# A change to a kernel

A Trainium2 kernel in Tile for eight cores. Each change is traced through the code before it is run; then its result is given, and at the end why.

## The inputs

From the reference program:

~~~python
D_MODEL = 1024
BATCH = 1
SEQ = 512
DEPTH = 2
HEAD_DIM = 64
SB_HEADS = 8
SB_WIDTH = SB_HEADS * HEAD_DIM
CONV_CH = 512
CONV_WIDTH = 3
ATT_HEADS = 16
KV_HEADS = 4
GQA_REP = ATT_HEADS // KV_HEADS
ATT_WIDTH = ATT_HEADS * HEAD_DIM
KV_WIDTH = KV_HEADS * HEAD_DIM
IDX_HEADS = 8
IDX_DIM = 64
TOPK_MAX = 256
REL_BUCKETS = 32
REL_MAX_DIST = 128
FFN_HIDDEN = ((-(-8 * D_MODEL // 3) + 255) // 256) * 256
QBLOCK = 128
EPS = 1e-6
N_EVEN = (DEPTH + 1) // 2
N_ODD = DEPTH // 2
EVEN_IN = 3 * SB_WIDTH + 3 * CONV_CH
ODD_IN = ATT_WIDTH + 2 * KV_WIDTH + IDX_HEADS * IDX_DIM + IDX_DIM + IDX_HEADS
kernel_name = "hybrid_stickbreak_shortconv_dsa_block"
_drawn_inputs = setup_float32
def setup_float32(seed: int = 0) -> dict:
    key = jax.random.key(0)
    ks = jax.random.split(key, 14)
    f32 = jnp.float32
    nrm = lambda k, shape, fan_in: jax.random.normal(k, shape, f32) * fan_in ** -0.5
    return {
        'x': jax.random.normal(ks[0], (BATCH, SEQ, D_MODEL), f32),
        'norm_mix': 1.0 + 0.01 * jax.random.normal(ks[1], (DEPTH, D_MODEL), f32),
        'norm_ffn': 1.0 + 0.01 * jax.random.normal(ks[2], (DEPTH, D_MODEL), f32),
        'ev_w_in': nrm(ks[3], (N_EVEN, D_MODEL, EVEN_IN), D_MODEL),
        'ev_conv_w': nrm(ks[4], (N_EVEN, CONV_WIDTH, CONV_CH), CONV_WIDTH),
        'ev_w_out': nrm(ks[5], (N_EVEN, SB_WIDTH + CONV_CH, D_MODEL), SB_WIDTH + CONV_CH),
        'od_w_in': nrm(ks[6], (N_ODD, D_MODEL, ODD_IN), D_MODEL),
        'od_q_gain': 1.0 + 0.01 * jax.random.normal(ks[7], (N_ODD, HEAD_DIM), f32),
        'od_k_gain': 1.0 + 0.01 * jax.random.normal(ks[8], (N_ODD, HEAD_DIM), f32),
        'od_w_out': nrm(ks[9], (N_ODD, ATT_WIDTH, D_MODEL), ATT_WIDTH),
        'rel_bias': 0.5 * jax.random.normal(ks[10], (REL_BUCKETS, ATT_HEADS), f32),
        'ffn_w_gate': nrm(ks[11], (DEPTH, D_MODEL, FFN_HIDDEN), D_MODEL),
        'ffn_w_up': nrm(ks[12], (DEPTH, D_MODEL, FFN_HIDDEN), D_MODEL),
        'ffn_w_down': nrm(ks[13], (DEPTH, FFN_HIDDEN, D_MODEL), FFN_HIDDEN),
    }
def setup_float32(seed=0):
    import zlib
    import numpy as np
    out = dict(_drawn_inputs(seed))
    spreads = {}
    factors = {'norm_mix': 3.191,
     'norm_ffn': 12.887,
     'od_q_gain': 48.44,
     'od_k_gain': 54.881,
     'rel_bias': 8.0}
    for name, (base, spread) in spreads.items():
        noise = np.random.default_rng([zlib.crc32(name.encode()), seed]).standard_normal(out[name].shape)
        drawn = base * np.exp(spread * noise) if base else spread * noise
        out[name] = __import__('jax').numpy.asarray(drawn.astype(out[name].dtype))
    for name, factor in factors.items():
        out[name] = (out[name] * factor).astype(out[name].dtype)
    return out
def setup_inputs():
    return {k: jnp.asarray(v).astype(jnp.bfloat16) for k, v in setup_float32(0).items()}
~~~

## The kernel

This version passes the check below. Parts that the changes do not touch are left out, as marked.

~~~python
import math
import numpy as np
import ml_dtypes
from contextlib import ExitStack
import concourse.bass as bass
from concourse import mybir
AF = mybir.ActivationFunctionType
ALU = mybir.AluOpType
AX = mybir.AxisListType
BF = mybir.dt.bfloat16
F16 = mybir.dt.float16
F32 = mybir.dt.float32
G = [list(range(8))]
CORE = ("core_a", "core_b", "hbm")
NEG = -1.0e30
EPS = 1e-6
ROUNDS = 7
HEADS = [(gp * 8 + r, gp * 8 + 4 + r) for gp in range(2) for r in range(4)]
LNEXP = "natural_log_exp_and_others"
def input_shard_spec():
    return {
        "ev_conv_w": (None, None, CORE),
        "ffn_w_gate": (None, None, CORE),
        "ffn_w_up": (None, None, CORE),
        "ffn_w_down": (None, CORE, None),
    }
def _bucket_of(dist):
    d = np.maximum(dist, 1).astype(np.float32)
    large = 16 + (np.log(d / np.float32(16)) / np.float32(math.log(8.0)) * np.float32(16)).astype(np.int32)
    large = np.minimum(large, 31)
    return np.where(dist < 16, dist, large)
def _consts():
    i = np.arange(128)
    same = (i[:, None] % 64) == (i[None, :] % 64)
    block = ((i[:, None] // 64) == (i[None, :] // 64))
    ones = np.ones((128, 128))
# ... lines 37 to 52 left out
    same = ((i[:, None] % 64) == (i[None, :] % 64)).astype(float)
# ... lines 54 to 64 left out
def kernel(tc, ins, outs):
# ... lines 66 to 77 left out
    with es:
        W = es.enter_context(tc.sbuf_pool(name="w", bufs=1))
        A = es.enter_context(tc.sbuf_pool(name="a", bufs=1))
        P = es.enter_context(tc.psum_pool(name="p", bufs=1))
        D = es.enter_context(tc.tile_pool(name="d", bufs=1, space=bass.MemoryType.DRAM))
        pid = nc.sync.partition_id()
        def ps(tag, shape=None, dt=F32):
            return P.tile(shape or [128, 512], dt, name="ps_" + tag, tag=tag)
        def sb(name, shape, dt=BF, tag=None):
            return A.tile(shape, dt, name=name, tag=tag or name)
        def fit(name, tag, cap, shape, dt=BF):
            t = A.tile([128, cap], dt, name=name, tag=tag)
            n = math.prod(shape[1:])
            ap = t[0:shape[0], 0:n]
            if len(shape) == 3:
                ap = ap.rearrange("p (a b) -> p a b", a=shape[1])
            elif len(shape) == 4:
                ap = ap.rearrange("p (a b c) -> p a b c", a=shape[1], b=shape[2])
            return ap
        pin = tc.keep_in_program_order
        def pin_pool():
            sends = [i for i in nc.cur_bb.bb.instructions if "RemoteDMA" in type(i).__name__]
            if len(sends) > 1:
                tc.add_manual_dep(sends[-1], sends[-2].name,
                                  mybir.DependencyInfo(mybir.DependencyClass.NoSync, mybir.DependencyReason.DATA), reason="send order")
        def coll(o, i, **kw):
            with tc.collective(replica_groups=G, shared_outs=[o], sems=1) as cc:
                inc = cc.remote_dma_broadcast_einops(o, i, remote_sem=cc.sems[0], **kw)
                cc.wait_inc(cc.sems[0], inc, acquire=[o])
        tc.keep_in_program_order(nc.scalar.preload_act_table_set(LNEXP))
        xn = [fit(f"xn{i}", f"og{i}", 1024, [128, 1024]) for i in range(4)]
        ident_t = W.tile([128, 128], BF, name="ident")
        nc.gpsimd.dma_start(out=ident_t[:], in_=ident_d[:, :])
        ident = ident_t[:]
        gsrc = W.tile([32, 128], BF, name="gsrc")
# ... lines 113 to 116 left out
        w0 = W.tile([128, 4096], BF, name="w0", tag="bias")[:, 0:3072].rearrange("p (k s c) -> p k s c", k=8, s=6)
        win = ins["ev_w_in"]
        for slot, sec in ((0, 0), (1, 3), (2, 1), (3, 4), (4, 2), (5, 5)):
# ... lines 120 to 122 left out
        C = W.tile([128, 2304], BF, name="C")
        nc.sync.dma_start(out=C[:, 0:384], in_=cst_d[:, 0:384])
        tri, m8, cmask, ones, block, anti, pairT, same, pairn = (C[:, 128 * k:128 * (k + 1)] for k in range(9))
        carry = C[:, 2176:2304]
        sel = C[:, 1152:2176].rearrange("p (h c m) -> p h c m", h=2, c=4)
        cw = W.tile([128, 3], BF, name="cw")
        xo = A.tile([128, 1024], BF, name="xo", tag="qs")[0:64]
# ... lines 130 to 132 left out
        wo0 = W.tile([128, 8, 1024], BF, name="wo0", tag="wo")
# ... lines 134 to 137 left out
        wg = W.tile([128, 8, 384], BF, name="wg")
        wu = W.tile([128, 8, 384], BF, name="wu")
        wd = W.tile([128, 3, 1024], BF, name="wd")
# ... lines 141 to 143 left out
        def load_up(l, ks=range(4)):
            for k in ks:
                for t_, nm in ((wg, "ffn_w_gate"), (wu, "ffn_w_up")):
                    nc.sync.dma_start(out=t_[:, 2 * k:2 * k + 2, 0:352], in_=ins[nm][l, k * 256:(k + 1) * 256, :].rearrange("(k p) c -> p k c", p=128))
        def load_down(l):
            for k in range(2):
                nc.sync.dma_start(out=wd[:, k, :], in_=ins["ffn_w_down"][l, k * 128:(k + 1) * 128, :])
            nc.sync.dma_start(out=wd[0:96, 2, :], in_=ins["ffn_w_down"][l, 256:352, :])
        load_up(0, (0,))
        cstf = W.tile([128, 258 + 3 * ROUNDS], F32, name="cstf")
        cm = W.tile([64, 512], BF, name="cm")
        qkg = W.tile([128, 2], BF, name="qkg")
        rb = W.tile([32, 16], BF, name="rb")
        oh = W.tile([32, 512], BF, name="oh")
# ... lines 158 to 161 left out
        w1 = W.tile([128, 8, 2120], BF, name="w1")
        wid = W.tile([128, 8, 2, 64], BF, name="wid")
        gate_d = D.tile([8, 64], BF, name="gate_d")
        def after(n, ap):
            g = nc.sync.dma_start(out=gate_d[n:n + 1, 0:ap.shape[1]], in_=ap)
            return tc.issue_after(g.ins)
        epsb = W.tile([128, 1], F32, name="epsb")
        nc.vector.memset(epsb[:], EPS)
        warm = W.tile([128, 512], BF, name="warm")
        nc.vector.memset(warm[:], 0.0)
        def warmup(n, lhsT=None, rhs=None, tag="t1"):
            pw_ = ps(tag)
            for _ in range(n):
                nc.tensor.matmul(pw_[:] if lhsT is None else pw_[0:lhsT.shape[1], :], lhsT if lhsT is not None else warm[:, 0:128], rhs if rhs is not None else warm[:], start=True, stop=True)
        mm = lambda *a, **k: pin(nc.tensor.matmul(*a, **k))
        act = lambda *a, **k: pin(nc.scalar.activation(*a, **k))
        dve = nc.vector
        ss = A.tile([128, 4], F32, name="ss")
        lnv = A.tile([128, 4], F32, name="lnv")
        rs = A.tile([128, 4], F32, name="rs")
        ptb = [[ps("z%d" % (2 * h + k), [128, 4, 256], BF) for k in range(2)] for h in range(2)]
        xTh = [A.tile([128, 8, 256], BF, name=f"xT{h}", tag=("xT", "xTb")[h]) for h in range(2)]
        pw0 = ps("t1")
        def square(t, eng):
            junk = sb("junk%d" % (t % 2), [128, 1024], BF, tag=("hl", "hr")[t % 2])
            if eng == 0:
                act(junk[:], xn[t][:], AF.Square, accum_out=ss[:, t:t + 1])
            else:
                pin(dve.scalar_tensor_tensor(out=junk[:], in0=xn[t][:], scalar=1.0, in1=xn[t][:],
                                             op0=ALU.mult, op1=ALU.mult, accum_out=ss[:, t:t + 1]))
        def fill0(n):
            for _ in range(n):
                mm(pw0[:], warm[:, 0:128], warm[:], start=True, stop=True)
        def turn_x(t):
            h, o = divmod(t, 2)
            for kt in range(8):
                pin(nc.tensor.transpose(ptb[h][kt // 4][:, kt % 4, o * 128:(o + 1) * 128], xn[t][:, kt * 128:(kt + 1) * 128], ident))
        def copy_x(h, kt, eng):
            src, g = ptb[h][kt // 4][:, kt % 4, :], gT[:, kt:kt + 1]
            if eng == 0:
                act(xTh[h][:, kt, :], src, AF.Copy, scale=g)
            else:
                pin(dve.tensor_scalar_mul(xTh[h][:, kt, :], src, g))
# ... lines 205 to 208 left out
        gT = W.tile([128, 32], F32, name="gT")
# ... lines 210 to 212 left out
        rhi = A.tile([128, 4], BF, name="rhi")
        rlo = A.tile([128, 4], BF, name="rlo")
        R = sb("R", [128, 512], F32, tag="x1")
        half = lambda h: slice(256 * h, 256 * h + 256)
        def row_scale(h):
            c_ = slice(2 * h, 2 * h + 2)
            act(lnv[:, c_], ss[:, c_], AF.Ln, bias=epsb[:], scale=1.0 / 1024)
            act(rs[:, c_], lnv[:, c_], AF.Exp, scale=-0.5)
        def split_scale(h):
            c_ = slice(2 * h, 2 * h + 2)
            pin(dve.tensor_copy(rhi[:, c_], rs[:, c_]))
            pin(dve.tensor_tensor(out=rlo[:, c_], in0=rs[:, c_], in1=rhi[:, c_], op=ALU.subtract))
        def spread_scale(h):
            pR = ps("z0", [128, 256])
            for t in range(2):
                for k, r_ in enumerate((rhi, rlo)):
                    mm(pR[:, t * 128:(t + 1) * 128], r_[:, 2 * h + t:2 * h + t + 1].to_broadcast([128, 128]), ident, start=k == 0, stop=k == 1)
            return pR
        kts = (4, 5, 6, 7, 0, 1, 2, 3)
        def proj(pp, slots, h, part=slice(0, 8)):
            for kt in kts[part]:
                mm(pp, w0[:, kt, slots, :], xTh[h][:, kt, :], start=kt == kts[0], stop=kt == kts[-1])
# ... lines 235 to 237 left out
        for kt in range(8):
# ... lines 239 to 241 left out
        for kt in (4, 5, 6, 7):
            copy_x(1, kt, 1)
        split_scale(0)
        for kt in (0, 1, 2, 3):
# ... lines 246 to 259 left out
        AT = A.tile([128, 512], BF, name="AT")
        BT = A.tile([128, 512], BF, name="BT")
        CV = A.tile([128, 512], BF, name="CV", tag="catR")
        gg = A.tile([128, 512], BF, name="gg")
        yy = fit("yy", "fsum0", 512, [128, 512], F32)
        cwf = A.tile([128, 3], F32, name="cwf")
        h_ = slice(64, 128)
        def scaled(dst, src, h):
            pin(dve.tensor_tensor(out=dst[:, half(h)], in0=src[:], in1=R[:, half(h)], op=ALU.mult))
        def gate(h):
            pin(dve.tensor_tensor(out=gg[h_, half(h)], in0=BT[h_, half(h)], in1=CV[h_, half(h)], op=ALU.mult))
        def conv0(h):
            if h:
                act(yy[h_, half(h)], gg[h_, half(h)], AF.Copy, scale=cwf[h_, 2:3])
            else:
                pin(dve.tensor_scalar_mul(yy[h_, half(h)], gg[h_, half(h)], cwf[h_, 2:3]))
        def conv(h, eng):
            a, b = 256 * h, 256 * h + 256
            for k in (1, 2):
                a_ = max(a, k)
                pin(dve.scalar_tensor_tensor(out=yy[h_, a_:b], in0=gg[h_, a_ - k:b - k], scalar=cwf[h_, 2 - k:3 - k], in1=yy[h_, a_:b], op0=ALU.mult, op1=ALU.add))
            pin(eng.tensor_tensor(out=cat4[h_, 2 * h:2 * h + 2], in0=own(AT[h_])[:, 2 * h:2 * h + 2], in1=own(yy[h_])[:, 2 * h:2 * h + 2], op=ALU.mult))
        cat = A.tile([128, 512], BF, name="cat")
# ... lines 283 to 317 left out
        for b in (3, 2, 1, 0):
            if b == 0:
# ... lines 320 to 322 left out
                vS0 = A.tile([128, 4, 64], BF, name="vS0")
# ... lines 324 to 337 left out
        for _ in range(3):
            mm(pw1[:], warm[:, 0:128], warm[:], start=True, stop=True)
        act(cat4[0:64], own(pO[:]), AF.Copy)
        pxo = ps("t0", [128, 8, 64], BF)
        for kt in range(8):
            pin(nc.tensor.transpose(pxo[:, kt, :], xo[:, kt * 128:(kt + 1) * 128], ident[0:64, 0:64]))
        xoT = A.tile([128, 8, 64], BF, name="xoT")
        pin(dve.tensor_copy(xoT[:], pxo[:]))
        ebf = W.tile([16, 1024], BF, name="ebf")
        eps_ = ps("t1", [16, 512])
        mm(eps_[:], rb[:], oh[:], start=True, stop=True)
        nc.gpsimd.memset(ebf[:, 512:1024], NEG)
        ed = D.tile([16, 1024], BF, name="ed")
        pin(dve.tensor_copy(ebf[:, 0:512], eps_[:]))
        catR = A.tile([128, 8, 64], BF, name="catR")
        coll(catR[:], cat[:].rearrange("p (s f) -> p s f", s=8), rearrange="R p S f -> S p R f")
        with after(0, catR[0:1, 0, 0:16]):
            load_up(0, (1, 2, 3))
            nc.sync.dma_start(out=cstf[:], in_=cstf_d[:, :])
            for hf in range(2):
                nc.sync.dma_start(out=qkg[hf * 64:(hf + 1) * 64, 0:1], in_=ins["od_q_gain"].rearrange("o d -> d o"))
                nc.sync.dma_start(out=qkg[hf * 64:(hf + 1) * 64, 1:2], in_=ins["od_k_gain"].rearrange("o d -> d o"))
            for c in range(4):
                nc.sync.dma_start(out=cm[16 * c:16 * c + 16, :], in_=causal_d[bass.ds(pid * 16 + 128 * c, 16), :])
        warmup(3, lhsT=cat[:, 0:128], tag="t0")
        def count(rows):
            return len(range(64)[rows])
        class Norm:
            def __init__(self, gcol, name):
                self.gcol, self.name = gcol, name
                self.pn = ps("t1", [128, 64])
                self.xg = sb("xg", [128, 8, 64], F32)
                self.sq = sb("sq", [128, 8, 64], BF)
            def feed(self, xt, kts=(0, 8), rows=slice(0, 64), mm=True, gain=True):
                (a, b) = kts
                pin(nc.scalar.activation(self.sq[:, a:b, rows], xt[:, a:b, rows], AF.Square))
                if mm:
                    self.sums(kts, rows)
                if gain:
                    self.gain(xt, kts, rows)
            def gain(self, xt, kts=(0, 8), rows=slice(0, 64)):
                (a, b) = kts
                pin(nc.vector.tensor_tensor(out=self.xg[:, a:b, rows], in0=xt[:, a:b, rows],
                                            in1=gT[:, self.gcol + a:self.gcol + b].unsqueeze(2).to_broadcast([128, b - a, rows.stop - rows.start]), op=ALU.mult))
            def sums(self, kts, rows):
                for kt in range(*kts):
                    self.last = nc.tensor.matmul(self.pn[:, rows], ones, self.sq[:, kt, rows], start=kt == 0, stop=kt == 7, skip_group_check=True)
                    pin(self.last)
            def rstd(self):
                l_ = sb("nl", [128, 64], F32)
                self.r = sb("nr", [128, 64], F32)
                nc.scalar.activation(l_[:], self.pn[:], AF.Ln, bias=epsb[:], scale=1.0 / 1024)
                nc.scalar.activation(self.r[:], l_[:], AF.Exp, scale=-0.5)
            def apply(self, h, kts=(0, 8), rows=slice(0, 64)):
                (a, b) = kts
                nc.vector.tensor_tensor(out=h, in0=self.xg[:, a:b, rows],
                                        in1=self.r[:, rows].unsqueeze(1).to_broadcast([128, b - a, count(rows)]), op=ALU.mult)
        def out_proj(w_, a_, tags, xres, xout, nm):
            for hf, cs in enumerate(((0, 6), (6, 8))):
                po = ps(tags[hf], [128, cs[1] - cs[0], 64])
                for ct in range(*cs):
                    for c in range(8):
                        nc.tensor.matmul(po[:, ct - cs[0], :], w_[:, c, ct * 128:(ct + 1) * 128], a_[:, c, :], start=c == 0, stop=c == 7)
                pin(nc.vector.tensor_tensor(out=xout[:, cs[0]:cs[1], :], in0=po[:], in1=xres[:, cs[0]:cs[1], :], op=ALU.add))
                nm.feed(xout, kts=cs, gain=False)
            nm.gain(xout)
        x1 = A.tile([128, 8, 64], F32, name="x1")
        nm = Norm(16, "h0")
        out_proj(wo0, catR, ("b0", "b1"), xoT, x1, nm)
        def ffn(RC, l, nm, more, back, steps, sems, outs_):
            NR = len(RC)
# ... lines 409 to 412 left out
            hs, halls = [], []
            for i, rows in enumerate(RC):
                h = fit(f"hs{l}_{i}", f"hs{i}", 160, [128, 8, count(rows)])
                nm.apply(h[:], rows=rows)
                hs.append(h)
                halls.append(fit(f"hall{l}_{i}", f"hall{i}", 1280, [128, 8, 8 * count(rows)]))
            if l == 0:
                with after(6, hs[-1][0:1, 0, 0:12]):
                    load_down(0)
            with tc.collective(replica_groups=G, shared_outs=[t[:] for t in halls] + outs_, sems=NR + sems) as cc:
                for i in range(NR):
                    inc = cc.remote_dma_broadcast_einops(halls[i][:], hs[i][:].rearrange("p k f -> p (k f)"), remote_sem=cc.sems[i], repeat="R p f -> S p R f")
                    cc.wait_inc(cc.sems[i], inc, acquire=[halls[i][:]])
                warmup(3, lhsT=hs[0][:].rearrange("p k f -> p (k f)")[:, 0:64], tag="t0")
                more(cc, halls)
                hds = {}
                def front(i):
# ... lines 430 to 432 left out
                    for m in range(3):
                        for pp, w_ in ((pg, wg), (pu, wu)):
                            for kt in range(8):
                                pin(nc.tensor.matmul(pp[:, m, :], w_[:, kt, m * 128:(m + 1) * 128], halls[i][:, :, kt * n:(kt + 1) * n], start=kt == 0, stop=kt == 7))
                    sg = fit(f"sgl{l}_{i}", f"sg{i % 2}", 480, [128, 3, 8 * n], F32)
                    pin(nc.scalar.activation(sg[:], pg[:], AF.Silu))
                    hd = fit(f"hid{l}_{i}", f"hid{i % 2}", 480, [128, 3, 8 * n])
                    pin(nc.vector.tensor_tensor(out=hd[:], in0=pu[:], in1=sg[:], op=ALU.mult))
                    hds[i] = hd
                for step, i in steps:
                    if step == "front":
                        front(i)
                    elif step == "back":
                        back(cc, i, hds[i])
                    else:
                        step(cc, i)
        def down(part, hd, n, tags, act_only=False):
            per = 1024 // (8 * n) // 2
            per = min(per, 8 // len(tags)) if len(tags) > 2 else per
            ct = k = 0
            while ct < 8:
# ... lines 454 to 459 left out
                if k % 2 == 0 or act_only:
                    cp = nc.scalar.activation(dst, src, AF.Copy)
                else:
                    cp = nc.vector.tensor_copy(dst, src)
                pin(cp)
                ct, k = c1, k + 1
        x2 = A.tile([128, 8, 64], F32, name="x2")
        RC0 = (slice(0, 12), slice(12, 32), slice(32, 52), slice(52, 64))
        NR = len(RC0)
        recs = [fit(f"rec0_{i}", f"rec{i}", 1280, [128, 8, 8 * count(r)]) for i, r in enumerate(RC0)]
        nm1 = []
        def more0(cc, halls):
            pass
        bias = W.tile([128, 4096], BF, name="bias", tag="bias")[:].rearrange("p (k c) -> p k c", k=8)
        def back0(cc, i, hd):
            n = count(RC0[i])
            if i == 0:
                with after(1, hd[0:1, 0, 0:12]):
                    for k in range(4):
                        nc.sync.dma_start(out=w1[:, 2 * k:2 * k + 2, 1536:2120], in_=w1v[:, 2 * k:2 * k + 2, 1536:2120])
                    for d2 in range(2):
                        nc.sync.dma_start(out=wid[:, :, d2, :], in_=w1v[:, :, 2048:2112])
                    nc.sync.dma_start(out=ed[:], in_=ebf[:])
            part = fit(f"part0_{i}", f"part{i}", 1280, [128, 8, 8, n])
            down(lambda c, d, pd: (part[:, :, c:d, :], pd[:].rearrange("p c (s f) -> p s c f", s=8)), hd, n,
                 ("b0", "b1", "z0", "z3") if i == NR - 1 else ("z2", "z3"))
            if i != 2:
                with after((2, 4, 0, 5)[i], part[0:1, 0, 7 if i else 0, 0:12]):
                    if i == 0:
                        for k in range(4):
                            nc.sync.dma_start(out=w1[:, 2 * k:2 * k + 2, 1024:1536], in_=w1v[:, 2 * k:2 * k + 2, 1024:1536])
                    for k in ((0, 1), (2, 3), (), (4, 5, 6, 7))[i]:
                        nc.sync.dma_start(out=w1[:, k, 0:1024], in_=w1v[:, k, 0:1024])
            inc = cc.remote_dma_broadcast_einops(recs[i][:], part[:].rearrange("p s c f -> p s (c f)"), remote_sem=cc.sems[NR + i], rearrange="R p S f -> S p R f")
            cc.wait_inc(cc.sems[NR + i], inc, acquire=[recs[i][:]])
            pin_pool()
            if i == NR - 1:
                tc.keep_in_program_order(nc.scalar.preload_act_table_set(LNEXP))
        def total0(cc, i):
            rows = RC0[i]
            n = count(rows)
            if not nm1:
                nm1.append(Norm(8, "h1"))
            if i < 2:
                psum = fit(f"fsum{i}", f"fsum{i}", (512, 160)[i], [128, 8, n], F32)
                pin(nc.vector.tensor_reduce(out=psum[:].rearrange("p c f -> p (c f)"), in_=recs[i][:].rearrange("p s f -> p f s"), op=ALU.add, axis=AX.X))
            else:
                psum = ps(("t0", "z1")[i - 2], [128, 8, n])
                for s in range(8):
                    pin(nc.tensor.matmul(psum[:], ident, recs[i][:, s, :], start=s == 0, stop=s == 7))
            pin(nc.vector.tensor_tensor(out=x2[:, :, rows], in0=psum[:], in1=x1[:, :, rows], op=ALU.add))
            nm1[0].feed(x2, rows=rows, mm=False, gain=i == 0)
            if i == NR - 1:
                nm1[0].gain(x2, rows=slice(RC0[1].start, 64))
        def sums0(cc, i):
            nm1[0].sums((0, 8), slice(RC0[1].start, 64) if i else RC0[0])
        def fill(n):
            def f(cc, tag):
                wps = ps(tag)
                for _ in range(n):
                    pin(nc.tensor.matmul(wps[:], warm[:, 0:128], warm[:], start=True, stop=True))
            return f
        ffn(RC0, 0, nm, more0, back0,
            [("front", 0), ("front", 1), ("back", 0), ("front", 2), ("back", 1), (total0, 0), ("front", 3), (sums0, 0), ("back", 2), ("back", 3),
             (fill(3), "z2"), (total0, 1), (total0, 2), (total0, 3), (sums0, 1)],
            NR, [t[:] for t in recs])
        nm = nm1[0]
        nm.rstd()
        with tc.issue_after(nm.last.ins):
            warmup(3, tag="b0")
        h1 = A.tile([128, 8, 64], BF, name="h1")
        for hf in range(2):
            nm.apply(h1[:, 4 * hf:4 * hf + 4, :], kts=(4 * hf, 4 * hf + 4))
        qi = A.tile([128, 4, 128], BF, name="qi")
        qb = A.tile([128, 8, 128], BF, name="qb")
        nc.gpsimd.memset(qi[:], 0.0)
        nc.gpsimd.memset(qb[:], 0.0)
        gq = W.tile([128, 2], F32, name="gq")
        kiT = A.tile([128, 64], BF, name="kiT")
        kiA = A.tile([128, 8, 64], BF, name="kiA")
        kA = fit("kA", "xT", 4096, [128, 8, 128])
        vD = D.tile([8, 64, 256], BF, name="vD")
        vS = A.tile([128, 4, 256], BF, name="vS")
        kn = A.tile([128, 128], BF, name="kn")
        kc = A.tile([128, 128], F32, name="kc")
        vO = A.tile([64, 256], BF, name="vO")
        wsel = A.tile([128, 4], F32, name="wsel")
        dwt = A.tile([128, 4, 128], BF, name="dwt")
        dwn = A.tile([128, 4, 128], BF, name="dwn")
        hsq = sb("hsq", [128, 512], BF)
        hl = sb("hl", [128, 512], F32)
        hr = sb("hr", [128, 512], F32)
        qs = sb("qs", [128, 512], F32)
        rmx = A.tile([128, 1], F32, name="rmx")
        thr = A.tile([128, ROUNDS, 2], F32, name="thr")
        rg = A.tile([128, 1], F32, name="rg")
        offs = A.tile([128, ROUNDS * 3], F32, name="offs")
        base = A.tile([128, 2], F32, name="base")
        klim = A.tile([128, 2], F32, name="klim")
        nc.gpsimd.memset(klim[:, 0:1], 384.0)
        nc.gpsimd.memset(klim[:, 1:2], 256.0)
        pre = A.tile([128, ROUNDS, 2], F32, name="pre")
        cnt = A.tile([128, ROUNDS, 2], F32, name="cnt")
        cnd = A.tile([128, ROUNDS, 2], BF, name="cnd")
        at = A.tile([128, 8, 64], BF, name="at")
        nmx = A.tile([128, 8], F32, name="nmx")
        mm = lambda *a, **k: pin(nc.tensor.matmul(*a, **k))
        act = lambda *a, **k: pin(nc.scalar.activation(*a, **k))
        dve = nc.vector
        def dummies(n, tag):
            pw_ = ps(tag) if isinstance(tag, str) else tag
            for _ in range(n):
                mm(pw_[:], warm[:, 0:128], warm[:], start=True, stop=True)
        with tc.collective(replica_groups=G, shared_outs=[kiA[:], kA[:], vD[:]], sems=3) as cc:
            pk = ps("z0", [128, 64])
            for kt in range(8):
                mm(pk[:], wid[:, kt, :, :], h1[:, kt, :], start=kt == 0, stop=kt == 7)
            act(kiT[:], pk[:], AF.Copy)
            inc = cc.remote_dma_broadcast_einops(kiA[:], kiT[:], remote_sem=cc.sems[0], repeat="R p f -> S p R f")
            cc.wait_inc(cc.sems[0], inc, acquire=[kiA[:]])
            with after(3, kiA[0:1, 0, 0:16]):
                wo1 = W.tile([128, 8, 1024], BF, name="wo1", tag="wo")
                for h2 in range(2):
                    for q4 in range(2):
                        r0 = HEADS[4 * q4][h2] * 64
                        for q2 in range(2):
                            nc.sync.dma_start(out=wo1[h2 * 64:(h2 + 1) * 64, 4 * q4 + 2 * q2:4 * q4 + 2 * q2 + 2, :],
                                              in_=ins["od_w_out"][0, r0 + q2 * 128:r0 + (q2 + 1) * 128, :].rearrange("(c p) n -> p c n", p=64))
                for gp in range(2):
                    for h in range(8):
                        ew = bass.AP(ed[:].tensor, (gp * 8 + h) * 1024, [[1, 16], [128, 4], [1, 624]])
                        nc.sync.dma_start(out=bias[16 * h:16 * h + 16, 4 * gp:4 * gp + 4, :], in_=ew[:, :, bass.ds(112 - pid * 16, 512)])
            pw = ps("z1", [128, 8])
            for h2 in range(2):
                for kt in range(8):
                    mm(pw[h2 * 64:h2 * 64 + 64, :], h1[:, kt, :], w1[:, kt, 2112:2120], start=kt == 0, stop=kt == 7)
            pqi = [ps("t0", [128, 2, 64]), ps("z2", [128, 2, 64])]
            for hp in range(4):
                for kt in range(8):
                    mm(pqi[hp // 2][:, hp % 2, :], w1[:, kt, 1536 + hp * 128:1536 + (hp + 1) * 128], h1[:, kt, :], start=kt == 0, stop=kt == 7)
            sc_ = 1.0 / math.sqrt(64 * 8)
            pwv = pw[:].rearrange("p (a b) -> p a b", b=2)
            pin(dve.tensor_scalar_mul(wsel[0:64, :], pwv[0:64, :, 0], sc_))
            pin(dve.tensor_scalar_mul(wsel[64:128, :], pwv[64:128, :, 1], sc_))
            for s in (slice(0, 64), slice(64, 128)):
                act(qi[s, 0:2, s], pqi[0][s], AF.Copy)
            for hp in range(4):
                pin(dve.tensor_scalar_mul(dwn[:, hp, :], pairn, wsel[:, hp:hp + 1]))
                pin(nc.gpsimd.tensor_scalar(out=dwt[:, hp, :], in0=same, scalar1=wsel[:, hp:hp + 1], scalar2=None, op0=ALU.mult))
            for s in (slice(0, 64), slice(64, 128)):
                pin(dve.tensor_copy(qi[s, 2:4, s], pqi[1][s]))
            pin(dve.tensor_scalar_mul(gq[:, 0:1], qkg[:, 0:1], 0.125))
            pin(dve.tensor_tensor(out=gq[:, 1:2], in0=gq[:, 0:1], in1=qkg[:, 1:2], op=ALU.mult))
            psn, psc = ps("t1", [128, 512]), ps("b1", [128, 512])
            sca = fit("sca", "xTb", 2048, [128, 1024])[:].bitcast(F32)
            pq = ps("b0", [128, 512])
            groups = [(j, h2) for j in range(8) for h2 in range(2)]
            def q_proj(n):
                for _ in range(min(n, len(groups))):
                    j, h2 = groups.pop(0)
                    c0 = HEADS[j][h2] * 64
                    for kt in range(8):
                        mm(pq[h2 * 64:h2 * 64 + 64, j * 64:(j + 1) * 64], w1[:, kt, c0:c0 + 64], h1[:, kt, :], start=kt == 0, stop=kt == 7)
            rls = []
            for hp in range(4):
                pdt = ps(("z0", "z1", "z2", "t0")[hp])
                mm(pdt[:], qi[:, hp, :], kiA[:].rearrange("p r (c f) -> p c r f", c=4), start=True, stop=True)
                rl = fit("rl%d" % hp, "og%d" % hp, 1024, [128, 512])
                if hp % 2 == 0:
                    act(rl[:], pdt[:], AF.Relu)
                else:
                    pin(dve.tensor_scalar_max(rl[:], pdt[:], 0.0))
                rls.append(rl)
            def score(p_, w_, hp, first=False):
                return mm(p_[:], w_[:, hp, :], rls[hp][:], start=first, stop=hp == 3, skip_group_check=True)
            for hp in range(4):
                score(psn, dwn, hp, hp == 0)
            pin(dve.reduce_max(out=rmx[:], in_=psn[:], axis=AX.X))
            mm(psc[:], pairT[0:64, :], cm[:], start=True, stop=False, skip_group_check=True)
            for hp in range(4):
                score(psc, dwt, hp)
            act(sca, psc[:], AF.Copy)
            prg = ps("t1", [128, 2])
            mm(prg[:, 0:1], cstf[:, 0:128], rmx[:], start=True, stop=True)
            mm(prg[:, 1:2], cstf[:, 128:256], rmx[:], start=True, stop=True)
            pin(dve.tensor_copy(rg[:], prg[:, 0:1]))
            pin(dve.scalar_tensor_tensor(out=thr[:, 0, :], in0=cstf[:, 256:258], scalar=rg[:], in1=prg[:, 1:2].to_broadcast([128, 2]), op0=ALU.mult, op1=ALU.add))
            pkk = ps("z1", [128, 128])
            for g in range(2):
# ... lines 649 to 652 left out
            def bias_mm(c, gps_, tag):
                w = 128 * (c + 1)
                pl = lgp[c] = ps(tag, [128, len(gps_), w])
                flat = pl[:].rearrange("p a b -> p (a b)")
                if len(gps_) > 1:
                    mm(flat, warm[:, 0:128], warm[:, 0:2 * w], start=True, stop=False, skip_group_check=True)
                for k, gp in enumerate(gps_):
                    lg[c, gp] = pl[:, k, :]
                    mm(lg[c, gp], anti, bias[:, 4 * gp + 3 - c, 0:w], start=len(gps_) == 1, stop=False, skip_group_check=True)
            def qk_mm(c, gps_):
                for gp in gps_:
                    mm(lg[c, gp], qb[:, 4 * gp + c, :], kA[:, :, gp * 64:(gp + 1) * 64].rearrange("p r (c f) -> p c r f", c=4)[:, 0:c + 1],
                       start=False, stop=c == 0, skip_group_check=True)
            def mask_mm(c, gps_, m, last):
                w = 128 * (c + 1)
                for gp in gps_:
                    mm(lg[c, gp][:, 0:min(w, 256)], sel[:, 1, c, :], m[:, 0:min(w, 256)], start=False, stop=last, skip_group_check=True)
                    if w > 256:
                        mm(lg[c, gp][:, 256:w], sel[:, 0, c, :], m[:, 0:w - 256], start=False, stop=last, skip_group_check=True)
            psk = []
            def cut_scores(h):
                if h == 0:
                    psk.append(ps("t0", [128, 256]))
                s, c_ = slice(64 * h, 64 * h + 64), slice(256 - 256 * h, 512 - 256 * h)
                mm(psk[0][s, :], pairT[0:64, s], cm[:, c_], start=True, stop=False, skip_group_check=True)
                for hp in range(4):
                    mm(psk[0][s, :], dwt[:, hp, s], rls[hp][:, c_], start=False, stop=hp == 3, skip_group_check=True)
            jd = sb("jd", [128, 512], BF, tag="AT")
            ja = sb("ja", [128, 512], BF, tag="BT")
            stp = lambda r: offs[:, 2 * ROUNDS + r:1 + 2 * ROUNDS + r]
            pnn = ps("t1", [128, ROUNDS])
            for r in range(ROUNDS):
                act(ja[:], sca, AF.Sign, scale=-1.0, bias=thr[:, r, 1:2], accum_out=cnt[:, r, 1:2])
                pin(dve.tensor_scalar(out=jd[:], in0=psc[:], scalar1=thr[:, r, 0:1], scalar2=None, op0=ALU.is_lt, op1=ALU.add, accum_out=cnt[:, r, 0:1]))
                if r == 0:
                    pin(dve.tensor_scalar_mul(offs[:], cstf[:, 258:258 + 3 * ROUNDS], rg[:]))
                pin(dve.tensor_tensor(out=cnd[:, r, :], in0=cnt[:, r, :], in1=klim[:], op=ALU.is_le))
                mm(pnn[:, r:r + 1], same, cnd[:, r, 0:1], start=True, stop=False, skip_group_check=True)
                mm(pnn[:, r:r + 1], same, cnd[:, r, 1:2], start=False, stop=True, skip_group_check=True)
                pin(dve.tensor_scalar_add(pre[:, r, :], offs[:, 2 * r:2 + 2 * r], thr[:, r, 0:1]))
                if r == 2:
                    pin(dve.scalar_tensor_tensor(out=kn[:], in0=kc[:], scalar=gq[:, 1:2], in1=hr[:, 0:128], op0=ALU.mult, op1=ALU.mult))
                if r + 1 < ROUNDS:
                    pin(dve.scalar_tensor_tensor(out=thr[:, r + 1, :], in0=pnn[:, r:r + 1].to_broadcast([128, 2]), scalar=stp(r), in1=pre[:, r, :], op0=ALU.mult, op1=ALU.add))
                if r == 0:
                    act(kc[:], pkk[:], AF.Copy)
                    act(hsq[:, 0:128], kc[:], AF.Square)
                    q_proj(3)
# ... lines 701 to 703 left out
                elif r == 1:
                    q_proj(4)
                    act(hl[:, 0:128], psk_[:], AF.Ln, bias=epsb[:], scale=1.0 / 64)
                    act(hr[:, 0:128], hl[:, 0:128], AF.Exp, scale=-0.5)
                elif r == 2:
                    inc = cc.remote_dma_broadcast_einops(kA, kn[:], remote_sem=cc.sems[1], repeat="R p f -> S p R f")
                    pin_pool()
                    cc.wait_inc(cc.sems[1], inc, acquire=[kA])
                    act(hsq[:], pq[:], AF.Square)
                    act(qs[:, 0:256], pq[:, 0:256], AF.Copy)
                    pss = ps("z2", [128, 512])
                    mm(pss[:], block, hsq[:], start=True, stop=True)
                    pv = ps("z1", [64, 256])
                    for kt in range(8):
                        mm(pv[:], h1[:, kt, :], w1[:, kt, 1280:1536], start=kt == 0, stop=kt == 7)
                elif r == 3:
                    act(hl[:], pss[:], AF.Ln, bias=epsb[:], scale=1.0 / 64)
                    cut_scores(0)
                    dummies(1, "z0")
                elif r == 4:
                    act(hr[:], hl[:], AF.Exp, scale=-0.5)
                    act(qs[:, 256:512], pq[:, 256:512], AF.Copy)
                    for gp in range(2):
                        for h2 in range(2):
                            s = slice(h2 * 64, h2 * 64 + 64)
                            v4 = lambda ap: ap[s, gp * 256:(gp + 1) * 256].rearrange("p (r c f) -> p c r f", r=4, c=4)
                            pin(nc.gpsimd.tensor_tensor(out=qb[s, gp * 4:gp * 4 + 4, s].rearrange("p c (r f) -> p c r f", r=4), in0=v4(qs), in1=v4(hr), op=ALU.mult))
                    cut_scores(1)
                    dummies(1, "z0")
                elif r == 5:
                    act(vO[:], pv[:], AF.Copy)
                    inc = cc.remote_dma_broadcast_einops(vD[:], vO[:], remote_sem=cc.sems[2], repeat="R p f -> S R p f")
                    pin_pool()
                    cc.wait_inc(cc.sems[2], inc, acquire=[vD[:]])
                    for q in range(8):
                        vload = nc.sync.dma_start(out=vS[16 * q:16 * q + 16, :, :], in_=vD[q].rearrange("(c f) n -> f c n", c=4))
                    bias_mm(3, (0,), "z0")
                    bias_mm(2, (0,), "z2")
                    bias_mm(3, (1,), "z1")
                    bias_mm(2, (1,), "b0")
            pin(dve.scalar_tensor_tensor(out=base[:], in0=pnn[:, ROUNDS - 1:ROUNDS].to_broadcast([128, 2]), scalar=stp(ROUNDS - 1), in1=pre[:, ROUNDS - 1, :], op0=ALU.mult, op1=ALU.add))
        with tc.issue_after(vload.ins):
            load_up(1)
            load_down(1)
        qk_mm(3, (0,))
        qk_mm(2, (0,))
        qk_mm(3, (1,))
        qk_mm(2, (1,))
        lo_, hi_ = base[:, 0:1], base[:, 1:2]
        psk = psk[0]
        ul = sb("ul", [128, 256], BF)
        ee = sb("ee", [128, 256], BF)
        cu = sb("cu", [128, 256], F16)
        vv = sb("vv", [128, 256], BF)
        cts = A.tile([128, 2], F32, name="cts")
        ctb = A.tile([128, 2], BF, name="ctb")
        room = A.tile([128, 1], F32, name="room")
        prm = ps("t1", [128, 1])
        pin(dve.tensor_scalar(out=ul[:], in0=psk[:], scalar1=lo_, scalar2=None, op0=ALU.is_lt, op1=ALU.add, accum_out=cts[:, 0:1]))
        pin(dve.scalar_tensor_tensor(out=ee[:], in0=psk[:], scalar=hi_, in1=ul[:], op0=ALU.is_lt, op1=ALU.subtract, accum_out=cts[:, 1:2]))
        act(ctb[:], cts[:], AF.Copy)
        mask_mm(3, (0, 1), ul, False)
        mask_mm(2, (0,), ul, False)
        mm(prm[:], same, ctb[:, 0:1], start=True, stop=False, skip_group_check=True)
        mm(prm[:], carry, ctb[:, 1:2], start=False, stop=True, skip_group_check=True)
        mask_mm(2, (1,), ul, False)
        pin(dve.tensor_tensor_scan(out=cu[:, ::-1], data0=ee[:, ::-1], data1=warm[:, 0:256], initial=0.0, op0=ALU.add, op1=ALU.add))
        pin(dve.tensor_scalar(out=room[:], in0=prm[:], scalar1=-1.0, scalar2=384.0, op0=ALU.mult, op1=ALU.add))
        pin(dve.scalar_tensor_tensor(out=vv[:], in0=cu[:], scalar=room[:], in1=ee[:], op0=ALU.is_le, op1=ALU.mult))
        bias_mm(1, (0, 1), "z3")
        mask_mm(3, (0, 1), vv, True)
        mask_mm(2, (0, 1), vv, True)
        qk_mm(1, (0, 1))
        prs, pts, pat = {}, {}, [ps("b1", [128, 2, 4, 64]), None]
        def r_max(c):
            if c < 2:
                pair = lgp[c][:]
                pin(dve.tensor_reduce(out=nmx[:, 2 * c:2 * c + 2], in_=pair, op=ALU.max, axis=AX.X, negate=True))
            else:
                for gp in range(2):
                    q = 2 * c + gp
                    pin(dve.reduce_max(out=nmx[:, q:q + 1], in_=lg[c, gp], axis=AX.X, negate=True))
        def expo(c, gp):
            q, w = 2 * c + gp, 128 * (c + 1)
            prs[q] = fit(f"pr{q}", ("part", "rec")[gp] + str(c), 1280, [128, w])
            act(prs[q], lg[c, gp], AF.Exp, bias=nmx[:, q:q + 1])
        def turn(c, gp, tag):
            q, n = 2 * c + gp, c + 1
            pts[q] = ps(tag, [128, n, 128], BF)
            for kt in range(n):
                pin(nc.tensor.transpose(pts[q][:, kt, :], prs[q][:, kt * 128:(kt + 1) * 128], ident))
        def apply_v(c, gp, on_act):
            q, n = 2 * c + gp, c + 1
            prT = A.tile([128, n, 128], BF, name=f"prT{q}", tag="prT%d" % (order.index((c, gp)) % 4))
            if on_act:
                act(prT[:], pts[q][:], AF.Copy)
            else:
                pin(dve.tensor_copy(prT[:], pts[q][:]))
            for h2 in range(2):
                s = slice(h2 * 64, h2 * 64 + 64)
                g = 2 * gp + h2
                for d in range(2):
                    for kt in range(n):
                        mm(pat[d][s, gp, :, 16 * c:16 * c + 16], ones[:, 0:64] if d else vS[:, kt, g * 64:(g + 1) * 64], prT[:, kt, s],
                           start=kt == 0, stop=kt == n - 1, skip_group_check=True)
        order = [(3, 0), (3, 1), (2, 0), (2, 1), (1, 0), (1, 1), (0, 0), (0, 1)]
        lden = fit("lden", "hl", 512, [128, 8, 64], F32)
        rden = fit("rden", "hr", 512, [128, 8, 64], F32)
        flat8 = lambda t, rows: t[:].rearrange("p a b c -> p (a b) c")[:, :, rows]
        def inverse(rows):
            act(lden[:, :, rows], flat8(pat[1], rows), AF.Ln)
            act(rden[:, :, rows], lden[:, :, rows], AF.Exp, scale=-1.0)
        def settle(rows):
            pin(dve.tensor_tensor(out=at[:, :, rows], in0=flat8(pat[0], rows), in1=rden[:, :, rows], op=ALU.mult))
        for k in range(len(order) + 3):
            if k < 8:
                if k % 2 == 0:
                    r_max(order[k][0])
                expo(*order[k])
            if k == 1:
                pat[1] = ps("z0", [128, 2, 4, 64])
            if 1 <= k <= 8:
                turn(*order[k - 1], ("t1", "z1", "z2")[(k - 1) % 3])
            if k >= 3:
                apply_v(*order[k - 3], on_act=k - 3 == 4)
            if k == 0:
                mask_mm(1, (0, 1), ul, False)
                mask_mm(1, (0, 1), vv, True)
                bias_mm(0, (0, 1), "t0")
                qk_mm(0, (0, 1))
            if k == 8:
                inverse(slice(16, 64))
        dummies(3, "t0")
        inverse(slice(0, 16))
        settle(slice(16, 64))
        settle(slice(0, 16))
        x3 = A.tile([128, 8, 64], F32, name="x3", tag="x1")
        nm = Norm(24, "h2")
        out_proj(wo1, at, ("z1", "z2"), x2, x3, nm)
        x3b = A.tile([128, 8, 64], BF, name="x3b")
        x3r = A.tile([128, 8, 64], BF, name="x3r")
        RC1 = (slice(0, 16), slice(16, 32), slice(32, 48), slice(48, 64, 2), slice(49, 64, 2))
        NR1 = len(RC1)
        recf = [fit(f"recf{i}", f"rec{i}", 1280, [128, 8, 8 * count(r)]) for i, r in enumerate(RC1)]
        outg = [fit(f"outg{i}", f"og{i}", 1024, [8 * count(r), 8, 128]) for i, r in enumerate(RC1)]
        lastp, outd = [], {}
        def more1(cc, halls):
            nc.vector.tensor_copy(x3b[:], x3[:])
            inc = cc.remote_dma_broadcast_einops(x3r[:], x3b[:], remote_sem=cc.sems[3 * NR1], rearrange="R p S f -> S p R f")
            pin_pool()
            cc.wait_inc(cc.sems[3 * NR1], inc, acquire=[x3r[:]])
        def back1(cc, i, hd):
            n = count(RC1[i])
            part = fit(f"part1_{i}", f"part{i}", 1280, [128, 8, 8 * n])
            lastp[:] = [part]
            if i in (1, 2):
                for q in ((2,), (3, 4))[i - 1]:
                    x3c[q] = A.tile([128, 8 * count(RC1[q])], BF, name=f"x3c{q}")
                    pin(nc.vector.tensor_copy(x3c[q][:].rearrange("p (r f) -> p r f", r=8), x3r[:, :, RC1[q]]))
            down(lambda c, d, pd: (part[:, c:d, :], pd[:]), hd, n,
                 ("z2", "z0", "z1", "b0") if i == NR1 - 1 else ("z3", "z2"), act_only=i in (1, 2, 3))
            inc = cc.remote_dma_broadcast_einops(recf[i][:], part[:], remote_sem=cc.sems[NR1 + i], rearrange="R p S f -> S p R f")
            cc.wait_inc(cc.sems[NR1 + i], inc, acquire=[recf[i][:]])
            pin_pool()
        tots, x3c = {}, {}
        def total1(cc, i):
            n = count(RC1[i])
            fs = A.tile([128, 8 * n], F32, name=f"fsm{i}")
            tots[i] = A.tile([128, 8 * n], BF, name=f"tot{i}")
            pin(nc.vector.tensor_reduce(out=fs[:], in_=recf[i][:].rearrange("p s f -> p f s"), op=ALU.add, axis=AX.X))
            pin(nc.vector.tensor_tensor(out=tots[i][:].rearrange("p (r f) -> p r f", r=8), in0=fs[:].rearrange("p (r f) -> p r f", r=8), in1=x3r[:, :, RC1[i]], op=ALU.add))
        def fin1(cc, i):
            n = count(RC1[i])
            pf = ps(("t0", "t1")[i % 2], [8 * n, 128])
            if i in tots:
                pin(nc.tensor.matmul(pf[:], tots[i][:], ident, start=True, stop=True))
            else:
                pin(nc.tensor.matmul(pf[:], x3c[i][:], ident, start=True, stop=False))
                for s in range(8):
                    pin(nc.tensor.matmul(pf[:], recf[i][:, s, :], ident, start=False, stop=s == 7))
            fo = A.tile([8 * n, 128], BF, name=f"fo{i}")
            if i == 1:
                pin(nc.scalar.activation(fo[:], pf[:], AF.Copy))
            else:
                pin(nc.vector.tensor_copy(fo[:], pf[:]))
            inc = cc.remote_dma_broadcast_einops(outg[i][:], fo[:], remote_sem=cc.sems[2 * NR1 + i], repeat="R p f -> S p R f")
            cc.wait_inc(cc.sems[2 * NR1 + i], inc, acquire=[outg[i][:]])
            pin_pool()
            c, step = RC1[i].start // 16, RC1[i].step or 1
            dst = out[0, 128 * c:128 * c + 128, :].rearrange("(p g) n -> g p n", g=step)[RC1[i].start % 16]
            outd[i] = lambda: nc.sync.dma_start(out=dst, in_=outg[i][:].rearrange("p s c -> p (s c)"))
            if i != 1:
                outd[i]()
        def store1(cc, i):
            with after(7, lastp[0][0:1, 4, 0:16]):
                outd[i]()
# ... lines 900 to 904 left out
~~~

## The check

Each version is built for the chip and then run in the instruction-level simulator with its race detector on. The run must end, and the outputs must be finite and agree with the reference within bounds. A version can fail by a data race, a semaphore race, a deadlock, NaN or inf, wrong values, a read of memory that it has not written, or a refusal by the build. The simulator fills memory that was never written with NaN and refuses most reads of bytes that still belong to an earlier tile. Tile gives a tile its slot at its first write; tiles of one tag take their slots in the order in which the code first writes them, while other ready work may be reordered; a deadlock over slots is found when the kernel is built. The race detector takes semaphore waits and drains, with what follows from them, as order. Queue order serves between TensorE's matmuls and transposes, except in the row-tile case below; on another engine it does not order a compute instruction's write after an earlier compute instruction's read, whatever the distance. It also counts as data races, when nothing orders them, two engines on one PSUM bank and 32-partition quadrant, reads included; two matmuls from different row tiles of one tiling mode into one bank and quadrant; and two Pool instructions in which different Q7 cores both read or both write the same 16 partitions, the cores being counted from each operand's start partition. A wait on an engine's compute instruction covers its earlier compute instructions. Most reads of SBUF or PSUM bytes last written under another tensor's name are refused, padding included.

## Change 1, to the kernel above

~~~diff
--- before.py
+++ after.py
@@ -539,7 +539,9 @@
         kiA = A.tile([128, 8, 64], BF, name="kiA")
         kA = fit("kA", "xT", 4096, [128, 8, 128])
         vD = D.tile([8, 64, 256], BF, name="vD")
-        vS = A.tile([128, 4, 256], BF, name="vS")
+        vS = fit("vS", "part3", 2048, [128, 4, 512])
+        vS5 = vS.rearrange("p c (g d) -> p c g d", g=4)
+        nc.gpsimd.memset(vS5[:, :, :, 64:128], 1.0)
         kn = A.tile([128, 128], BF, name="kn")
         kc = A.tile([128, 128], F32, name="kc")
         vO = A.tile([64, 256], BF, name="vO")
@@ -736,7 +738,7 @@
                     pin_pool()
                     cc.wait_inc(cc.sems[2], inc, acquire=[vD[:]])
                     for q in range(8):
-                        vload = nc.sync.dma_start(out=vS[16 * q:16 * q + 16, :, :], in_=vD[q].rearrange("(c f) n -> f c n", c=4))
+                        vload = nc.sync.dma_start(out=vS5[16 * q:16 * q + 16, :, :, 0:64], in_=vD[q].rearrange("(c f) (g d) -> f c g d", c=4, g=4))
                     bias_mm(3, (0,), "z0")
                     bias_mm(2, (0,), "z2")
                     bias_mm(3, (1,), "z1")
@@ -800,21 +802,22 @@
             else:
                 pin(dve.tensor_copy(prT[:], pts[q][:]))
             for h2 in range(2):
-                s = slice(h2 * 64, h2 * 64 + 64)
-                g = 2 * gp + h2
-                for d in range(2):
-                    for kt in range(n):
-                        mm(pat[d][s, gp, :, 16 * c:16 * c + 16], ones[:, 0:64] if d else vS[:, kt, g * 64:(g + 1) * 64], prT[:, kt, s],
-                           start=kt == 0, stop=kt == n - 1, skip_group_check=True)
+                v0 = 256 * gp + 64 * h2
+                for kt in range(n):
+                    mm(pat[h2][:, gp, :, 16 * c:16 * c + 16], vS[:, kt, v0:v0 + 128], prT[:, kt, h2 * 64:h2 * 64 + 64],
+                       start=kt == 0, stop=kt == n - 1, skip_group_check=True)
         order = [(3, 0), (3, 1), (2, 0), (2, 1), (1, 0), (1, 1), (0, 0), (0, 1)]
         lden = fit("lden", "hl", 512, [128, 8, 64], F32)
         rden = fit("rden", "hr", 512, [128, 8, 64], F32)
         flat8 = lambda t, rows: t[:].rearrange("p a b c -> p (a b) c")[:, :, rows]
         def inverse(rows):
-            act(lden[:, :, rows], flat8(pat[1], rows), AF.Ln)
+            for h2 in range(2):
+                act(lden[64 * h2:64 * h2 + 64, :, rows], flat8(pat[h2], rows)[64 - 64 * h2:128 - 64 * h2], AF.Ln)
             act(rden[:, :, rows], lden[:, :, rows], AF.Exp, scale=-1.0)
         def settle(rows):
-            pin(dve.tensor_tensor(out=at[:, :, rows], in0=flat8(pat[0], rows), in1=rden[:, :, rows], op=ALU.mult))
+            for h2 in range(2):
+                s = slice(64 * h2, 64 * h2 + 64)
+                pin(dve.tensor_tensor(out=at[s, :, rows], in0=flat8(pat[h2], rows)[s], in1=rden[s, :, rows], op=ALU.mult))
         for k in range(len(order) + 3):
             if k < 8:
                 if k % 2 == 0:
~~~

### Trace

1. The diff, hunk by hunk.
- Hunk 1: `vS` changes from its own SBUF tile [128,4,256] to `fit("vS", "part3", 2048, [128, 4, 512])`, in pool A under tag `part3`. `vS5` is its (g d) view with d = 128, and a gpsimd memset writes 1.0 to d 64:128.
- Hunk 2: the eight `vload` DMAs write d 0:64 of `vS5` from `vD`, split (g d).
- Hunk 3: `apply_v` issues one [128,128] x [128,64] matmul per kt and h2 into `pat[h2]` (banks b1 and z0), with weights `vS[:, kt, v0:v0+128]`. `inverse` takes two `Ln` calls with partition halves swapped, and `settle` takes two products.

2. Layout of the new `vS`. Each kt row holds four blocks of 128: values in 0:64, ones in 64:128. In `v0 = 256 * gp + 64 * h2`, gp=0 h2=0 gives columns 0:128, values of g 0 then ones. gp=0 h2=1 gives 64:192, the ones of g 0 then the values of g 1. gp=1 h2=1 gives 320:448, the ones of g 2 then the values of g 3; the end 448 is within 512. So `pat[0]` has numerators on partitions 0:64 and sums on 64:128, and `pat[1]` the reverse.

3. Do `inverse` and `settle` pick the right halves? For h2=0, `flat8(pat[0], rows)[64:128]` goes to `lden[0:64]`; for h2=1, `flat8(pat[1], rows)[0:64]` goes to `lden[64:128]`. `settle` multiplies `pat[0][0:64]` and `pat[1][64:128]` by the matching `rden` halves. The values agree with the old meaning. Each VectorE product takes one PSUM input and one SBUF input, which is legal, and the `Ln` is an ACT read of PSUM starting at partition 64 or 0, quadrant starts.

4. Accumulation flags. `start=kt == 0` clears the bank's has_written bits on all four quadrants, but not its data, as the Trainium skill's PSUM page states. For c=3 the kt runs 0, 1, 2, 3, and this group ends before the next begins in that bank, since `mm` pins the order. For h2=1 the other bank is used. For c=0, kt=0 is both start and stop. Finished columns keep their data, so this closes.

5. DMA shapes. The destination `vS5[16q:16q+16, :, :, 0:64]` is [16,4,4,64]; the source `vD[q]` is [64,256], rearranged to f=16, c=4, g=4, d=64. They agree. The memset bytes (d 64:128) and the DMA bytes (d 0:64) are disjoint, and between them cover every column that the weights read, under the name `vS`. No NaN arises there.

6. Space. Tag `part3` grows from 1280 to 2048 elements, 2560 to 4096 bytes per partition. The old `vS` tile of 2048 bytes goes. The net is 512 bytes fewer, so capacity is no concern.

7. Who else holds tag `part3`? Pool A is `bufs=1`, so the tag has one slot.
- `part0_3`, from `fit(f"part0_{i}", f"part{i}", ...)` with i=3, in the first ffn. Its last accessor is the send for i=3, which does not depend on `vS`. The memset of `vS` waits for it and then takes the slot.
- `pr6`. `prs[q] = fit(f"pr{q}", ("part", "rec")[gp] + str(c), 1280, [128, w])` with c=3, gp=0 gives q=6 and tag `"part" + "3"`.
- `part1_3`, in the second ffn.

8. Can `pr6` get the slot while `vS` is live? Order of first writes under `part3`: `part0_3`, `vS` (the memset, before the attention collective), `pr6` (the Exp in `expo(3, 0)`), `part1_3`. A tile's slot is released only after all its accessors. The accessors of `vS` are the memset, the eight DMAs, and the matmuls of `apply_v`.

9. The final loop by hand.
- k=0: `order[0]` is (3,0), so `expo(3, 0)` writes `pr6`. It needs the `part3` slot, hence the release of `vS`.
- k=1: `turn(3, 0, "t1")` transposes `pr6` into `pts[6]`.
- k=3: `apply_v(3, 0)` copies `pts[6]` to `prT6`, then issues matmuls with `vS[:, kt, 0:128]`. This is the first PE read of `vS`.
- k=5, a middle trip: `apply_v(2, 0)` reads `vS` again.
- k=10, the last: `apply_v(0, 1)` reads `vS`, its last accessor.

The release of `vS` therefore waits for matmuls at k=3 to 10. The k=3 matmuls need `prT6`, which needs `pts[6]`, which needs `pr6`, which needs the release of `vS`. The cycle is closed.

10. Does something break it? Is `vS` perhaps written later than `pr6`? No: its memset stands before `pr6`, and tiles of one tag are first written in code order. Is there a second slot? No, `bufs=1`. Does `fit` reuse one tile? No, it calls `A.tile` each time, so `pr6` is a new tile. Reordering of ready work cannot help, because the dependence runs through data. Previously `vS` had its own tag, and `pr6` waited only for `part0_3`.

11. The other reused tags: c=2 gives `part2`, c=1 `part1`, c=0 `part0`, and gp=1 gives `rec0` to `rec3`. None of them holds `vS`, so only `part3` collides. Left-out lines (`down`, `front`, `fin1`) have no part in this cycle.

12. Weighing. Layout, flags, halves, shapes and space all hold. The one fault is that `pr6` and the still needed `vS` share the single `part3` slot, on every schedule, and it is met when the kernel is scheduled during the build, before any value is computed. The forecast is a slot deadlock.

Verdict before the run: it deadlocks (chance of passing: 2 in 100).

### Result

The version deadlocked.

~~~text
concourse.bass_interp.DeadlockException: Deadlock detected!
Tile pr6_1511 (needed by I-1512, InstActivation from kernel.py::569) is waiting for a slot of tag 'part3' of pool 'a' (bufs=1); all of that tag's slots are held by vS_1024.
If the tiles on a line above must be live at the same time, raise bufs= for their tag or give some of them another tag.
Core 0, ins I-1524, InstActivation from kernel.py::569 deadlocked waiting for instruction I-1512, InstActivation from kernel.py::569 to start in instruction I-1524
Core 0, ins I-1527, InstMatmult from kernel.py::796 deadlocked waiting for instruction I-1512, InstActivation from kernel.py::569 to complete in instruction I-1527
Core 0, ins I-1528, InstMatmult from kernel.py::796 deadlocked waiting for instruction I-1512, InstActivation from kernel.py::569 to complete in instruction I-1528
Core 0, ins I-1528, InstMatmult from kernel.py::796 deadlocked waiting for instruction I-1527, InstMatmult from kernel.py::796 to start in instruction I-1528
Core 0, ins I-1529, InstMatmult from kernel.py::796 deadlocked waiting for instruction I-1528, InstMatmult from kernel.py::796 to start in instruction I-1529
Core 0, ins I-1530, InstMatmult from kernel.py::796 deadlocked waiting for instruction I-1527, Ins
~~~

## Trying a fix

Steps 8 and 9 found this: pr6_1511 waits for the one slot of `part3`, held by vS_1024. One repair is to supply a tag idle through k=10. `part4` is one: only the later `part1_4` takes it, since `RC0` has four parts and `expo` uses c up to 3.

~~~diff
--- before.py
+++ after.py
@@ -540,5 +540,5 @@
         kA = fit("kA", "xT", 4096, [128, 8, 128])
         vD = D.tile([8, 64, 256], BF, name="vD")
-        vS = fit("vS", "part3", 2048, [128, 4, 512])
+        vS = fit("vS", "part4", 2048, [128, 4, 512])
         vS5 = vS.rearrange("p c (g d) -> p c g d", g=4)
         nc.gpsimd.memset(vS5[:, :, :, 64:128], 1.0)
~~~

`part3` again passes from `part0_3` to `pr6` to `part1_3`, so the cycle is gone. `part4` goes from `vS` to `part1_4`, whose write comes after the attention. The slot growth of 1536 bytes merely moves from `part3` to `part4`, so the total stays 512 bytes below the passing kernel. The risk left is a fault that the deadlock hid, in the swapped halves or the strided loads; both check out by hand. Chance of passing: 89 in 100.

The patched version was refused by the build.

~~~text
ValueError: Unable to balance aps with more than 3 dims for APs vS_1024 and vD_1023 with shapes [16, 16, 1, 64] and [16, 4, 4, 64]; aps [[2048, 16], [128, 16], [1, 1], [1, 64]] and [[256, 16], [4096, 4], [64, 4], [1, 64]]
Generated at kernel.py:741
ant_traceback:   File "test.py", line 546, in test_kernel
_ret = kernel(tc, ins, outs)
File "kernel.py", line 741, in kernel
vload = nc.sync.dma_start(out=vS5[16 * q:16 * q + 16, :, :, 0:64], in_=vD[q].rearrange("(c f) (g d) -> f c g d", c=4, g=4))
I-1430:  SP DMACopy wait:S[DMAHW0_88]>=192 wait:S[DMAHOSTGEN2_88]>=64 wait:S[DMAHOSTGEN3_88]>=48 wait:S[collective_3_88]>=32 out=[sym_ap(vS_1024)] in=[sym_ap(vD_1023)] queue=qSPDynamicHW mode=Copy oob_is_err=True cce_op=AluOpType.bypass single_packet=False ant_dge_precooked=False  update:S[DMAHW0_88]+=16 layer=timed_kernel
~~~

### A second try, on top of the first

The slot deadlock is gone, and a fault that it hid now shows: the build refuses the `vload` line of the change. On the `vS` side c and g merge into 16 steps of 128, so the message lists `[2048, 16]`, `[128, 16]` and 64 elements. The `vD` side has f at 256, c at 4096, g at 64 and d at 1: c cannot merge with g, since four steps of 64 make 256, not 4096. Matching both sides needs four dims, and only three can be balanced. The old load had g and d contiguous on both sides, hence three. A repair has to supply transfers with at most three dims and the same bytes. One load per q and c does so: f, g and d remain. The printed code has no other load into `vS5`.

~~~diff
--- before.py
+++ after.py
@@ -739,5 +739,6 @@
                     cc.wait_inc(cc.sems[2], inc, acquire=[vD[:]])
                     for q in range(8):
-                        vload = nc.sync.dma_start(out=vS5[16 * q:16 * q + 16, :, :, 0:64], in_=vD[q].rearrange("(c f) (g d) -> f c g d", c=4, g=4))
+                        for c in range(4):
+                            vload = nc.sync.dma_start(out=vS5[16 * q:16 * q + 16, c, :, 0:64], in_=vD[q, 16 * c:16 * c + 16, :].rearrange("f (g d) -> f g d", g=4))
                     bias_mm(3, (0,), "z0")
                     bias_mm(2, (0,), "z2")
~~~

Each load is now [16, 4, 64] on both sides, three dims, and row 16c + f of `vD[q]` still reaches partition 16q + f, block c. The count of loads rises from 8 to 32, and all are tracked against the memset and the matmuls. `vload` ends as the last one, as the following `issue_after` expects. The remaining risk is a race or a wrong half that neither earlier run reached; steps 2 to 4 hold, which leaves it small. Chance of passing: 86 in 100.

The patched version passed the check.

The run confirms both repairs together; the patched version was not run on a chip. It cures both faults, keeps the change whole and gives up only the eight single loads, now 32 smaller ones. Its pass covers the swapped halves, though no run tested a hunk alone. The first forecast's "both check out by hand" is false for the strided loads: the build refused them. That only `part1_4` shares `part4` was read from the printed lines; the passing run met no clash with a user in the left-out ones. No other printed place needs mending.

## Why change 1 failed

The deciding rule is that a tag's slot stays held until the last access of its tile; with `bufs=1` the next tile of the tag cannot be written while an earlier one is still to be read. The message names the tag, its `bufs` and the tile that holds the slot; that the readers of `vS` need `pr6` is read from the code. Before the change `vS` had a tag of its own, so `expo(3, 0)` never waited for its readers.

The second rule comes from the refusal: the access patterns of a DMA's two sides must be balanced with no more than three dims. The dims of a side's last contiguous run count as one in the match only where that run is contiguous on both sides. Here each side alone comes down to three dims, `vS` by merging c with g and `vD` by merging g with d, but the merged run of `vD` is cut to the 64 elements that are contiguous in `vS`, so four remain there. The old load was protected because its g and d stayed one contiguous run on both sides. Once ones stood between the values in SBUF, that run broke there, and the interleaved c and f of `vD` could not make up for it.

On a chip. The build stops while the instructions are being ordered, so no program exists and nothing reaches a chip.

The trace in hindsight. Steps 8 and 9 decided the printed result. Step 12 says "The one fault", which is false: the load of hunk 2 was a second one, hidden while the build stopped earlier. Step 5 compared shapes and covered bytes, which do agree, but did not count the dims that remain once both sides are matched.

One remark is false, without effect: step 11 lists `fin1` among the left-out lines, but `fin1` is printed whole; only `down` and `front` have lines left out. Recounted: 2560 to 4096 bytes for the tag, less the old 2048, is 512 fewer; q = 6; columns 320:448 for the last weight block; the last `apply_v` at k = 10.

The first result says nothing about the closures on halves, accumulation flags and DMA shapes. The patched version keeps the change's `apply_v`, `inverse` and `settle` lines, and passes with them.

To carry over. When a tile is moved onto an existing tag in a `bufs=1` pool, expand the computed tag names such as `"part" + str(c)`, and check that no read of the moved tile depends on the next tile of that tag. When a DMA's layout changes on one side, merge on each side the dims that step on evenly, but leave an SBUF side's partition dim apart, cut the last contiguous run to what is contiguous on both sides, and count what is left on each side: neither equal shapes nor three dims on each side alone are enough.
